# A change to a kernel

A Trainium2 kernel in Tile. Each change is traced through the code before it is run; then its result is given, and at the end why.

## The inputs

From the reference program:

~~~python
D_MODEL = 1024
BATCH = 1
SEQ = 512
DEPTH = 1
FOURIER_GROUPS = 4
FOURIER_WIDTH = D_MODEL // 2
FOURIER_GROUP_DIM = FOURIER_WIDTH // FOURIER_GROUPS
MLA_HEADS = 8
QK_NOPE_DIM = 64
QK_ROPE_DIM = 32
V_HEAD_DIM = (D_MODEL // 2) // MLA_HEADS
Q_LORA_RANK = 384
KV_LORA_RANK = 256
Q_BLOCK = 128
ROPE_THETA = 10000.0
D_FF = 2816
NORM_EPS = 1e-6
N_ADA = 9
W_IN_COLS = FOURIER_WIDTH + Q_LORA_RANK + KV_LORA_RANK + QK_ROPE_DIM + 2 * D_MODEL
SPLIT_1 = FOURIER_WIDTH
SPLIT_2 = SPLIT_1 + Q_LORA_RANK
SPLIT_3 = SPLIT_2 + KV_LORA_RANK
SPLIT_4 = SPLIT_3 + QK_ROPE_DIM
kernel_name = "hybrid_fourier_mla_macaron_adaln_encoder"
_drawn_inputs = setup_inputs
def setup_inputs(seed: int = 0) -> dict:
    key = jax.random.key(seed)
    ks = jax.random.split(key, 24)
    f32 = jnp.float32
    def w(k, shape, fan_in, gain=1.0):
        return (jax.random.normal(k, shape, f32) * (gain * fan_in ** -0.5)).astype(f32)
    def gain(k, shape):
        return 1.0 + 0.02 * jax.random.normal(k, shape, f32)
    L, D = DEPTH, D_MODEL
    x = jax.random.normal(ks[0], (BATCH, SEQ, D), f32)
    c = jax.random.normal(ks[1], (BATCH, D), f32)
    offs = jax.random.randint(ks[2], (BATCH, 1), 0, 1024, dtype=jnp.int32)
    positions = (offs + jnp.arange(SEQ, dtype=jnp.int32)[None, :]).astype(jnp.int32)
    return {
        "x": x,
        "c": c,
        "positions": positions,
        "ada_w": w(ks[3], (L, D, N_ADA * D), D, 0.2),
        "ada_b": 0.02 * jax.random.normal(ks[4], (L, N_ADA * D), f32),
        "ffn1_norm": gain(ks[5], (L, D)),
        "ffn1_w_gate": w(ks[6], (L, D, D_FF), D),
        "ffn1_w_up": w(ks[7], (L, D, D_FF), D),
        "ffn1_w_down": w(ks[8], (L, D_FF, D), D_FF),
        "mix_norm": gain(ks[9], (L, D)),
        "w_in": w(ks[10], (L, D, W_IN_COLS), D),
        "q_norm": gain(ks[11], (L, Q_LORA_RANK)),
        "w_q_up": w(ks[12], (L, Q_LORA_RANK, MLA_HEADS * (QK_NOPE_DIM + QK_ROPE_DIM)), Q_LORA_RANK),
        "kv_norm": gain(ks[13], (L, KV_LORA_RANK)),
        "w_kv_up": w(ks[14], (L, KV_LORA_RANK, MLA_HEADS * (QK_NOPE_DIM + V_HEAD_DIM)), KV_LORA_RANK),
        "w_fourier_out": w(ks[15], (L, FOURIER_WIDTH, D), FOURIER_WIDTH),
        "w_mla_out": w(ks[16], (L, MLA_HEADS * V_HEAD_DIM, D), MLA_HEADS * V_HEAD_DIM),
        "w_out": w(ks[17], (L, D, D), D),
        "ffn2_norm": gain(ks[18], (L, D)),
        "ffn2_w_gate": w(ks[19], (L, D, D_FF), D),
        "ffn2_w_up": w(ks[20], (L, D, D_FF), D),
        "ffn2_w_down": w(ks[21], (L, D_FF, D), D_FF),
        "final_norm": gain(ks[22], (D,)),
    }
def setup_inputs(seed=0):
    import zlib
    import numpy as np
    out = dict(_drawn_inputs(seed))
    spreads = {}
    factors = {'ada_b': 4.585,
     'ffn1_norm': 8.0,
     'mix_norm': 8.0,
     'q_norm': 8.0,
     'w_q_up': 8.0,
     'kv_norm': 8.0,
     'w_kv_up': 5.728,
     'w_mla_out': 5.274,
     'ffn2_norm': 64.0,
     'final_norm': 8.194}
    for name, (base, spread) in spreads.items():
        noise = np.random.default_rng([zlib.crc32(name.encode()), seed]).standard_normal(out[name].shape)
        drawn = base * np.exp(spread * noise) if base else spread * noise
        out[name] = __import__('jax').numpy.asarray(drawn.astype(out[name].dtype))
    for name, factor in factors.items():
        out[name] = (out[name] * factor).astype(out[name].dtype)
    return out
~~~

## The kernel

This version passes the check below.

~~~python
from contextlib import ExitStack
import numpy as np
import concourse.bass as bass
import concourse.tile as tile
from concourse import mybir
from concourse.masks import make_identity
from concourse._compat import with_exitstack
F32 = mybir.dt.float32
F32R = mybir.dt.float32r
I32 = mybir.dt.int32
AF = mybir.ActivationFunctionType
ALU = mybir.AluOpType
AX = mybir.AxisListType
PSUM = bass.MemoryType.PSUM
P = 128
D = 1024
S = 512
HALF = S // 2
DFF = 2816
NF = DFF // P
NC = D // P
NADA = 9
HEADS = 8
NOPE, ROPE, VD = 64, 32, 64
QR, KVR = 384, 256
FW = 512
NG = FW // P
EPS = 1e-6
SM_SCALE = float((NOPE + ROPE) ** -0.5)
PARTS = (6, 6, 6, 4)
SLOT = 1024
NSLOT = 28
NRAW = 5
NSPLIT = 6
LEAD = 3
SH1, SC1, G1, SH2, SC2, G2, SH3, SC3, G3 = range(9)
def _two_pi_parts():
    two_pi = 6.283185307179586476925286766559
    c1 = 6.28125
    c2 = float(np.float32(np.floor((two_pi - c1) * 2.0**20) / 2.0**20))
    c3 = float(np.float32(two_pi - c1 - c2 + 2.4492935982947064e-16))
    d = float(np.remainder(np.longdouble(2.0**13), np.longdouble("6.28318530717958647692528676655900577")))
    e = float(np.remainder(np.longdouble(2.0**22), np.longdouble("6.28318530717958647692528676655900577")))
    d = d - two_pi if d > np.pi else d
    e = e - two_pi if e > np.pi else e
    d1, e1 = np.round(d * 1024) / 1024, np.round(e * 1024) / 1024
    return (c1, c2, c3), (d1, d - d1), (e1, e - e1)
@with_exitstack
def encoder_layer(ctx: ExitStack, tc: tile.TileContext, a: dict):
    nc = tc.nc
    const = ctx.enter_context(tc.tile_pool(name="const", bufs=1))
    wpool = ctx.enter_context(tc.tile_pool(name="wpool", bufs=NRAW))
    flex = ctx.enter_context(tc.tile_pool(name="flex", bufs=NSLOT))
    tmp = ctx.enter_context(tc.tile_pool(name="tmp", bufs=2))
    ps = ctx.enter_context(tc.tile_pool(name="ps", bufs=4, space=PSUM))
    count = [0]
    def nm(base):
        count[0] += 1
        return f"{base}_{count[0]}"
    def pbank(tag="mm", bufs=6):
        return ps.tile([P, S], F32, tag=tag, name=nm("ps_" + tag), bufs=bufs)
    def slot():
        return flex.tile([P, 2, S], F32R, tag="f", name=nm("f"))
    def slot32():
        return flex.tile([P, 2, S], F32, tag="f", name=nm("g"))
    def fetch(src, n):
        raw = wpool.tile([P, SLOT], F32, tag="raw", name=nm("raw"))
        nc.sync.dma_start(raw[:, :n], src)
        return raw
    def split(raw, n, engine=nc.vector):
        hi = wpool.tile([P, SLOT], F32R, tag="hi", name=nm("hi"), bufs=NSPLIT)
        lo = wpool.tile([P, SLOT], F32R, tag="lo", name=nm("lo"), bufs=NSPLIT)
        nc.scalar.copy(hi[:, :n], raw[:, :n])
        engine.tensor_sub(lo[:, :n], raw[:, :n], hi[:, :n].bitcast(F32))
        return hi, lo
    def unit(src, n, engine=nc.vector):
        return split(fetch(src, n), n, engine)
    def mm3(out, lh, ll, rh, rl, first, last):
        nc.tensor.matmul(out, lhsT=lh, rhs=rh, start=first, stop=False)
        nc.tensor.matmul(out, lhsT=lh, rhs=rl, start=False, stop=False)
        nc.tensor.matmul(out, lhsT=ll, rhs=rh, start=False, stop=last)
    def split_to(hi, lo, src):
        nc.scalar.copy(hi, src)
        nc.vector.tensor_sub(lo, src, hi.bitcast(F32))
    ident = const.tile([P, P], F32, name="ident")
    ones = const.tile([P, P], F32, name="ones")
    nc.gpsimd.memset(ones, 1.0)
    first_table = const.tile([P, 1], F32, name="first_table")
    crow = slot32()[0:1]
    nc.sync.dma_start(crow, a["c"].rearrange("o (h t) -> o h t", h=2))
    x = [slot32() for _ in range(NC // 2)]
    def xs(c, lo=0, hi=S):
        return x[c // 2][:, c % 2, lo:hi]
    for i in range(NC // 2):
        nc.sync.dma_start(x[i], a["xT"][2 * i * P:2 * (i + 1) * P, :].rearrange("(c p) t -> p c t", p=P))
    make_identity(nc, ident)
    nhalf = const.tile([P, 2], F32, name="nhalf")
    nc.gpsimd.memset(nhalf, -0.5)
    cb = slot32()
    sq1 = [slot32() for _ in range(NC // 2)]
    acc1 = sq1[0][:, 0]
    mod = const.tile([P, 72], F32, name="mod")
    def ada_dot(j):
        raw = fetch(a["ada_w"][j], D)
        nc.vector.scalar_tensor_tensor(raw, raw, 1.0, cb.rearrange("p c t -> p (c t)"), op0=ALU.mult, op1=ALU.mult,
                                       accum_out=mod[:, j:j + 1])
    def inv_rms(sq, n, width, tag=("aux", 2)):
        R = pbank("aux", 2)
        los = range(0, width, HALF)
        tots, rs, dgs = [], [], []
        for lo in los:
            tot = pbank(*tag)
            for t in range(2):
                nc.tensor.matmul(tot[:, t:t + 1], lhsT=sq[:, lo + t * P:lo + (t + 1) * P], rhs=ones[:, 0:1],
                                 start=True, stop=True)
            tots.append(tot)
        for tot in tots:
            ms = tmp.tile([P, 2], F32, tag="ms", name=nm("ms"))
            nc.vector.tensor_scalar(ms, tot[:, :2], 1.0 / n, EPS, op0=ALU.mult, op1=ALU.add)
            r = tmp.tile([P, 2], F32, tag="r", name=nm("r"))
            nc.gpsimd.tensor_tensor(r, ms, nhalf, op=ALU.pow)
            rs.append(r)
        for r in rs:
            dg = tmp.tile([P, HALF], F32, tag="dg", name=nm("dg"))
            for t in range(2):
                nc.vector.tensor_scalar_mul(dg[:, t * P:(t + 1) * P], ident, r[:, t:t + 1])
            dgs.append(dg)
        for lo, dg in zip(los, dgs):
            nc.tensor.matmul(R[:, lo:lo + HALF], lhsT=ones, rhs=dg, start=True, stop=True)
        return R[:, :width]
    with tc.manual_schedule(engines={mybir.EngineType.DVE, mybir.EngineType.Activation}):
        nc.scalar.activation(first_table, ones[:, 0:1], AF.Silu)
        for i in range(NC // 2):
            for c in range(2):
                nc.scalar.activation(sq1[i][:, c], xs(2 * i + c), AF.Square)
            nc.vector.tensor_add(sq1[i][:, 0], sq1[i][:, 0], sq1[i][:, 1])
            if i:
                nc.vector.tensor_add(acc1, acc1, sq1[i][:, 0])
            if i < 2:
                p = pbank()
                nc.tensor.matmul(p, lhsT=ones[0:1, :], rhs=crow[:, i], start=True, stop=True)
                nc.scalar.activation(cb[:, i], p, AF.Silu)
        ada_dot(SC1 * NC)
        small = const.tile([P, a["small"].shape[1]], F32, name="small")
        nc.sync.dma_start(small, a["small"])
        R1 = inv_rms(acc1, D, S, ("mm", 6))
        ada_dot(SH1 * NC)
    o = 0
    cols = {}
    for name, n in (("ada_b", 72), ("n1", 8), ("nm", 8), ("n2", 8), ("nf", 8), ("qn", 3), ("kvn", 2),
                    ("freq", 1), ("phase", 1), ("sgn", 1)):
        cols[name] = small[:, o:o + n]
        o += n
    def ada_bias(j):
        nc.vector.tensor_add(mod[:, j:j + 1], mod[:, j:j + 1], cols["ada_b"][:, j:j + 1])
    def ada(j):
        ada_dot(j)
        ada_bias(j)
    def mod_of(block, c=None):
        return mod[:, block * NC:(block + 1) * NC] if c is None else mod[:, block * NC + c:block * NC + c + 1]
    G = {k: const.tile([P, NC], F32, name="G" + k) for k in ("1", "2", "3")}
    gate = {k: const.tile([P, NC], F32, name="gate" + k) for k in ("1", "3")}
    def make_G(key, norm, sc, c):
        nc.vector.scalar_tensor_tensor(G[key][:, c:c + 1], mod_of(sc, c), 1.0, cols[norm][:, c:c + 1],
                                       op0=ALU.add, op1=ALU.mult)
    class SumSq:
        def __init__(self, width):
            self.acc = tmp.tile([P, S], F32, tag="ssum", name=nm("ssum"))
            self.width, self.n = width, 0
        def add(self, src):
            w = self.width
            if self.n == 0:
                nc.scalar.activation(self.acc[:, :w], src, AF.Square)
            else:
                sq = tmp.tile([P, S], F32, tag="sq", name=nm("sq"))
                nc.scalar.activation(sq[:, :w], src, AF.Square)
                nc.vector.tensor_add(self.acc[:, :w], self.acc[:, :w], sq[:, :w])
            self.n += 1
    def scaled(c, lo, hi, R, key):
        t = tmp.tile([P, S], F32, tag="t", name=nm("t"))
        nc.vector.scalar_tensor_tensor(t[:, :hi - lo], xs(c, lo, hi), G[key][:, c:c + 1], R,
                                       op0=ALU.mult, op1=ALU.mult)
        return t[:, :hi - lo]
    def shifted(h, c, lo, hi, t, sh):
        nc.scalar.activation(h[c][:, 0, lo:hi], t, AF.Identity, bias=mod_of(sh, c))
        nc.vector.scalar_tensor_tensor(h[c][:, 1, lo:hi], t, mod_of(sh, c), h[c][:, 0, lo:hi].bitcast(F32),
                                       op0=ALU.add, op1=ALU.subtract)
    def make_h(h, lo, hi, ssq, key, sh):
        R = inv_rms(ssq.acc, D, hi - lo)
        for c in range(NC):
            shifted(h, c, lo, hi, scaled(c, lo, hi, R, key), sh)
    halves = ((0, HALF), (HALF, S))
    def ffn(h, wg, wu, wd, gk, lead, background, after):
        def hidden(pg, pu):
            sg = tmp.tile([P, S], F32, tag="sg", name=nm("sg"))
            nc.scalar.activation(sg, pg, AF.Silu)
            nc.vector.tensor_mul(sg, pu, sg)
            s = slot()
            split_to(s[:, 0], s[:, 1], sg)
            return s
        def products(f, w, out, lo, hi):
            for c in range(NC):
                cs = slice(c * P, (c + 1) * P)
                mm3(out[:, lo:hi], w[0][:, cs], w[1][:, cs], h[c][:, 0, lo:hi], h[c][:, 1, lo:hi],
                    c == 0, c == NC - 1)
        f0 = 0
        for pi, nk in enumerate(PARTS):
            act = []
            f = f0
            if pi == 0 and lead is not None:
                act += [hidden(*p) for p in lead()]
                f += LEAD
            elif pi == 0:
                w = [unit(t[i], D) for i in range(2) for t in (wg, wu)]
                out = [pbank() for _ in w]
                for lo, hi in halves:
                    for i in range(4):
                        products(f + i // 2, w[i], out[i], lo, hi)
                for i in range(2):
                    act.append(hidden(*out[2 * i:2 * i + 2]))
                f += 2
            for f in range(f, f0 + nk):
                g, u = unit(wg[f], D), unit(wu[f], D)
                pg, pu = pbank(), pbank()
                products(f, g, pg, 0, S)
                products(f, u, pu, 0, S)
                act.append(hidden(pg, pu))
                background()
            last = pi == len(PARTS) - 1
            if not last:
                for m in range(NC):
                    dh, dl = unit(wd[m, :, f0:f0 + nk, :], nk * P)
                    out = pbank()
                    for k in range(nk):
                        ks = slice(k * P, (k + 1) * P)
                        mm3(out, dh[:, ks], dl[:, ks], act[k][:, 0], act[k][:, 1], k == 0, k == nk - 1)
                    nc.vector.scalar_tensor_tensor(xs(m), out, gate[gk][:, m:m + 1], xs(m),
                                                   op0=ALU.mult, op1=ALU.add)
            else:
                units = []
                for m in range(0, NC, 2):
                    raw = wpool.tile([P, SLOT], F32, tag="raw", name=nm("raw"))
                    for j in range(2):
                        nc.sync.dma_start(raw[:, j * nk * P:(j + 1) * nk * P], wd[m + j, :, f0:f0 + nk, :])
                    units.append(split(raw, 2 * nk * P))
                for lo, hi in halves:
                    ssq = SumSq(hi - lo)
                    for m in range(NC):
                        dh, dl = units[m // 2]
                        out = pbank()
                        for k in range(nk):
                            ks = slice(((m % 2) * nk + k) * P, ((m % 2) * nk + k + 1) * P)
                            mm3(out[:, :hi - lo], dh[:, ks], dl[:, ks], act[k][:, 0, lo:hi], act[k][:, 1, lo:hi],
                                k == 0, k == nk - 1)
                        nc.vector.scalar_tensor_tensor(xs(m, lo, hi), out[:, :hi - lo], gate[gk][:, m:m + 1],
                                                       xs(m, lo, hi), op0=ALU.mult, op1=ALU.add)
                        ssq.add(xs(m, lo, hi))
                    after(lo, hi, ssq)
            f0 += nk
    h1 = [slot() for _ in range(NC)]
    def lead():
        out = [pbank() for _ in range(2 * LEAD)]
        for c in range(NC):
            if c:
                ada_dot(SC1 * NC + c)
                ada_dot(SH1 * NC + c)
            ada_bias(SC1 * NC + c)
            ada_bias(SH1 * NC + c)
            make_G("1", "n1", SC1, c)
            raw = fetch(a["lead"][c], 2 * LEAD * P)
            shifted(h1, c, 0, S, scaled(c, 0, S, R1, "1"), SH1)
            wh, wl = split(raw, 2 * LEAD * P, engine=nc.gpsimd)
            for w, part in ((wh, 0), (wh, 1), (wl, 0)):
                for i in range(2 * LEAD):
                    nc.tensor.matmul(out[i], lhsT=w[:, i * P:(i + 1) * P], rhs=h1[c][:, part],
                                     start=c == 0 and w is wh and part == 0, stop=c == NC - 1 and w is wl)
        return [out[2 * i:2 * i + 2] for i in range(LEAD)]
    half_pair = slot32()
    tq = [half_pair[:, 0], half_pair[:, 1]]
    table = slot32()[:, 0]
    smat = const.tile([64, P], F32, name="smat")
    def rope_tables():
        (c1, c2, c3), (d1, d2), (e1, e2) = _two_pi_parts()
        M0, M13, M22 = 1.5 * 2.0**23, 1.5 * 2.0**36, 1.5 * 2.0**45
        V = nc.vector
        ang, s1, s2 = slot32(), slot32(), slot32()
        A, B, C, E, F, H = ang[:, 0], ang[:, 1], s1[:, 0], s1[:, 1], s2[:, 0], s2[:, 1]
        nc.gpsimd.dma_start(smat, a["smat"])
        pos = tmp.tile([P, S], I32, tag="sg", name="pos")
        nc.gpsimd.dma_start(pos, a["positions"].broadcast_to([P, S]))
        yield
        V.tensor_copy(A, pos)
        V.tensor_scalar_mul(A, A, cols["freq"])
        V.tensor_scalar(B, A, M13, M13, op0=ALU.add, op1=ALU.subtract)
        yield
        V.tensor_sub(A, A, B)
        V.tensor_scalar(C, B, M22, M22, op0=ALU.add, op1=ALU.subtract)
        V.tensor_sub(B, B, C)
        yield
        V.tensor_scalar_mul(E, B, d2 * 2.0**-13)
        V.scalar_tensor_tensor(F, B, d1 * 2.0**-13, A, op0=ALU.mult, op1=ALU.add)
        V.scalar_tensor_tensor(A, C, e1 * 2.0**-22, F, op0=ALU.mult, op1=ALU.add)
        yield
        V.scalar_tensor_tensor(B, C, e2 * 2.0**-22, E, op0=ALU.mult, op1=ALU.add)
        V.tensor_scalar(C, A, float(1.0 / (2 * np.pi)), M0, op0=ALU.mult, op1=ALU.add)
        V.tensor_scalar(E, C, M0, None, op0=ALU.subtract)
        yield
        V.scalar_tensor_tensor(F, E, -c1, A, op0=ALU.mult, op1=ALU.add)
        V.scalar_tensor_tensor(A, E, -c2, F, op0=ALU.mult, op1=ALU.add)
        V.scalar_tensor_tensor(F, E, -c3, A, op0=ALU.mult, op1=ALU.add)
        yield
        V.tensor_add(A, F, B)
        V.tensor_scalar(C, A, cols["phase"], None, op0=ALU.add)
        V.tensor_scalar(E, C, float(np.pi), float(-2 * np.pi), op0=ALU.is_gt, op1=ALU.mult)
        yield
        V.tensor_add(F, C, E)
        V.tensor_scalar(H, F, 3.1415925, -3.1415925, op0=ALU.min, op1=ALU.max)
        nc.scalar.activation(table, H, AF.Sin, scale=cols["sgn"])
        yield
        nc.gpsimd.memset(tq[0][0:64], SM_SCALE)
        nc.gpsimd.memset(tq[1][64:128], SM_SCALE)
        V.tensor_scalar_mul(tq[0][64:128], table[64:128], SM_SCALE)
        V.tensor_scalar_mul(tq[1][0:64], table[0:64], SM_SCALE)
        yield
    def later_ada():
        for b, c in [(G1, c) for c in range(NC)] + [(b, c) for c in range(NC) for b in (SC2, SH2)] + \
                [(b, c) for b in (G2, SC3, SH3, G3) for c in range(NC)]:
            ada(b * NC + c)
            if b in (SC2, SC3):
                make_G("2" if b == SC2 else "3", "nm" if b == SC2 else "n2", b, c)
            if b in (G1, G3):
                k = "1" if b == G1 else "3"
                nc.vector.tensor_scalar_mul(gate[k][:, c:c + 1], mod_of(b, c), 0.5)
            yield
    ada_steps, rope_steps = later_ada(), rope_tables()
    calls = [0]
    def background():
        calls[0] += 1
        for _ in range(3 if calls[0] <= 3 else 2):
            next(ada_steps, None)
        if calls[0] >= 6:
            next(rope_steps, None)
    h2 = [slot() for _ in range(NC)]
    ffn(h1, a["wg1"], a["wu1"], a["wd1"], "1", lead, background,
        lambda lo, hi, ssq: make_h(h2, lo, hi, ssq, "2", SH2))
    xd = a["xd"]
    for i in range(NC // 2):
        nc.gpsimd.dma_start(xd[i], x[i])
    def in_weights(i):
        return unit(a["win"][i], D)
    def in_products(w, out, lo, hi):
        for c in range(NC):
            cs = slice(c * P, (c + 1) * P)
            mm3(out[:, lo:hi], w[0][:, cs], w[1][:, cs], h2[c][:, 0, lo:hi], h2[c][:, 1, lo:hi], c == 0, c == NC - 1)
    def in_chunk(i):
        w, out = in_weights(i), pbank()
        in_products(w, out, 0, S)
        return out
    I_KV, I_Q, I_U, I_GA, I_GB = 1, 3, 6, 10, 18
    w4 = [in_weights(i) for i in range(4)]
    o4 = [pbank() for _ in w4]
    for lo, hi in halves:
        for w, out in zip(w4, o4):
            in_products(w, out, lo, hi)
    K = [slot() for _ in range(2)]
    kt = tmp.tile([P, S], F32, tag="sg", name="kt")
    nc.vector.tensor_mul(kt[0:64], o4[0][0:64], table[0:64])
    lat = []
    kv_sq, q_sq = SumSq(S), SumSq(S)
    def keep(p, sq):
        t = slot32()
        nc.scalar.copy(t[:, 0], p)
        sq.add(t[:, 0])
        lat.append(t)
    keep(o4[1], kv_sq)
    keep(o4[2], kv_sq)
    keep(o4[3], q_sq)
    keep(in_chunk(I_Q + 1), q_sq)
    def latent(ts, sq, rank, norm):
        R = inv_rms(sq.acc, rank, S)
        for i, t in enumerate(ts):
            nc.vector.scalar_tensor_tensor(t[:, 1], t[:, 0], cols[norm][:, i:i + 1], R, op0=ALU.mult, op1=ALU.mult)
            s = slot()
            split_to(s[:, 0], s[:, 1], t[:, 1])
            yield s
    pkr = pbank()
    nc.tensor.matmul(pkr, lhsT=smat, rhs=kt[0:64], start=True, stop=True)
    split_to(K[0][64:128, 0], K[0][64:128, 1], pkr[64:128])
    split_to(K[1][0:64, 0], K[1][0:64, 1], pkr[0:64])
    kvl = list(latent(lat[:2], kv_sq, KVR, "kvn"))
    keep(in_chunk(I_Q + 2), q_sq)
    uf = []
    def fourier_in(g):
        p = in_chunk(I_U + g)
        t = tmp.tile([P, S], F32, tag="sg", name=nm("u"))
        nc.scalar.copy(t, p)
        eo = tmp.tile([P, S], F32, tag="sg", name=nm("eo"))
        nc.vector.tensor_add(eo[:, :HALF], t[:, :HALF], t[:, HALF:])
        nc.vector.tensor_sub(eo[:, HALF:], t[:, :HALF], t[:, HALF:])
        s = slot()
        split_to(s[:, 0], s[:, 1], eo)
        uf.append(s)
        next(ada_steps, None)
    fourier_in(0)
    ql = list(latent(lat[2:], q_sq, QR, "qn"))
    for g in range(1, NG):
        fourier_in(g)
    ga = [slot32() for _ in range(NC // 2)]
    gb = [slot32() for _ in range(NC // 2)]
    def gate_chunk(m):
        p = in_chunk(I_GA + m)
        nc.scalar.activation((ga if m < NC else gb)[m % NC // 2][:, m % 2], p, AF.Sigmoid)
        next(ada_steps, None)
    gate_chunk(0)
    csh, csl = unit(a["cs"], 2 * P)
    td = [unit(a["td"][s], SLOT) for s in range(2)]
    yf = []
    for g in range(NG):
        po = pbank()
        abs_ = []
        for s in range(2):
            p = pbank()
            for j in range(2):
                rs = slice(s * HALF + j * P, s * HALF + (j + 1) * P)
                mm3(p[:, j * HALF:(j + 1) * HALF], uf[g][:, 0, rs], uf[g][:, 1, rs], csh[:, :HALF], csl[:, :HALF],
                    True, True)
            ab = slot()
            split_to(ab[:, 0], ab[:, 1], p)
            abs_.append(ab)
        gate_chunk(1 + g)
        for s in range(2):
            n = 0
            for j in range(2):
                for part in range(2):
                    rs = slice(j * HALF + part * P, j * HALF + (part + 1) * P)
                    ts_ = slice(n * HALF, (n + 1) * HALF)
                    mm3(po[:, s * HALF:(s + 1) * HALF], abs_[s][:, 0, rs], abs_[s][:, 1, rs],
                        td[s][0][:, ts_], td[s][1][:, ts_], n == 0, n == 3)
                    n += 1
        y = slot()
        yv = y.rearrange("p h (m s) -> p h s m", s=2)
        pv = po.rearrange("p (s m) -> p s m", s=2)
        nc.scalar.copy(yv[:, 0], pv)
        nc.vector.tensor_sub(yv[:, 1], pv, yv[:, 0].bitcast(F32))
        yf.append(y)
    for m in range(1 + NG, 2 * NC):
        gate_chunk(m)
    for _ in ada_steps:
        pass
    v = []
    def make_values(hv):
        vw = unit(a["wv"][hv], S)
        v.append([slot() for _ in range(2)])
        for j2 in range(2):
            p = pbank()
            for j in range(2):
                js = slice((2 * j2 + j) * P, (2 * j2 + j + 1) * P)
                for k in range(2):
                    ks = slice(k * HALF, (k + 1) * HALF)
                    mm3(p[:, j * HALF:(j + 1) * HALF], kvl[k][:, 0, js], kvl[k][:, 1, js], vw[0][:, ks], vw[1][:, ks],
                        k == 0, k == 1)
            t = v[hv][j2].rearrange("p j (r d) -> p (j r) d", d=4 * VD)
            p = p.rearrange("p (r d) -> p r d", d=2 * VD)
            for src, hi, lo in ((p[:, :, :VD], t[:, :, :VD], t[:, :, VD:2 * VD]),
                                (p[:, :, VD:], t[:, :, 3 * VD:], t[:, :, 2 * VD:3 * VD])):
                split_to(hi, lo, src)
    def values(hd, j):
        cs = slice(j % 2 * S + hd % 4 * P, j % 2 * S + (hd % 4 + 1) * P)
        return v[hd // 4][j // 2].rearrange("p j n -> p (j n)")[:, cs]
    def keys(pair):
        w = unit(a["wk"][pair], 2 * P, nc.gpsimd)
        p = pbank()
        for k in range(2):
            ks = slice(k * P, (k + 1) * P)
            mm3(p, w[0][:, ks], w[1][:, ks], kvl[k][:, 0], kvl[k][:, 1], k == 0, k == 1)
        split_to(K[0][0:64, 0], K[0][0:64, 1], p[0:64])
        return p
    def odd_keys(p):
        split_to(K[1][64:128, 0], K[1][64:128, 1], p[64:128])
    def queries(hd):
        par = hd % 2
        w = unit(a["wq"][hd], 3 * P, nc.gpsimd)
        p = pbank()
        for k in range(3):
            ks = slice(k * P, (k + 1) * P)
            mm3(p, w[0][:, ks], w[1][:, ks], ql[k][:, 0], ql[k][:, 1], k == 0, k == 2)
        qt = tmp.tile([P, S], F32, tag="sg", name=nm("qt"))
        nc.vector.tensor_mul(qt, p, tq[par])
        q = slot()
        split_to(q[:, 0], q[:, 1], qt)
        return q
    class Head:
        def __init__(self, hd, q):
            self.hd, self.q = hd, q
            self.st = tmp.tile([P, 12], F32, tag="st", name=nm("st"), bufs=3)
            pr = [slot32() for _ in range(2)]
            self.pr = [pr[c // 2][:, c % 2] for c in range(4)]
            self.pts = []
        def scores(self, c):
            kh, kl = K[self.hd % 2][:, 0], K[self.hd % 2][:, 1]
            st, pr, js = self.st, self.pr[c], slice(c * P, (c + 1) * P)
            sc = pbank()
            mm3(sc, self.q[:, 0, js], self.q[:, 1, js], kh, kl, True, True)
            nc.vector.tensor_reduce(st[:, c:c + 1], sc, axis=AX.X, op=ALU.max, negate=True)
            nc.scalar.activation(pr, sc, AF.Exp, bias=st[:, c:c + 1], accum_out=st[:, 4 + c:5 + c])
            nc.vector.reciprocal(st[:, 8 + c:9 + c], st[:, 4 + c:5 + c])
            nc.gpsimd.tensor_scalar(pr, pr, st[:, 8 + c:9 + c], 1.0, op0=ALU.mult, op1=ALU.mult)
        def turned(self, j):
            if j == 0:
                self.po = pbank()
            pp = pbank("aux", 2)
            for c in range(4):
                nc.tensor.transpose(pp[:, c * P:(c + 1) * P], self.pr[c][:, j * P:(j + 1) * P], ident)
            s = slot()
            split_to(s[:, 0], s[:, 1], pp)
            self.pts.append(s)
        def product(self, j):
            w = values(self.hd, j)
            for part in range(2):
                nc.tensor.matmul(self.po, lhsT=w, rhs=self.pts[j][:, part], start=j == 0 and part == 0,
                                 stop=j == 3 and part == 1)
        def out(self):
            par, pair = self.hd % 2, self.hd // 2
            if par == 0:
                oat.append(slot())
            rows, other = slice(par * 64, par * 64 + 64), slice(64 - par * 64, 128 - par * 64)
            t = tmp.tile([P, S], F32, tag="t", name=nm("o"))
            nc.scalar.copy(t[rows], self.po[other])
            nc.vector.tensor_add(t[rows], self.po[rows], t[rows])
            split_to(oat[pair][rows, 0], oat[pair][rows, 1], t[rows])
    oat = []
    def fourier_out(m):
        wh, wl = unit(a["wfo"][m], NG * P)
        out = pbank()
        for k in range(NG):
            ks = slice(k * P, (k + 1) * P)
            mm3(out, wh[:, ks], wl[:, ks], yf[k][:, 0], yf[k][:, 1], k == 0, k == NG - 1)
        nc.vector.tensor_mul(ga[m // 2][:, m % 2], out, ga[m // 2][:, m % 2])
    def ya(m):
        return ga[m // 2][:, m % 2]
    for m in range(4):
        fourier_out(m)
    make_values(0)
    odd_keys(keys(0))
    first = Head(0, queries(0))
    fourier_out(4)
    fourier_out(5)
    for c in range(4):
        first.scores(c)
    q_next = [queries(1)]
    fourier_out(6)
    fourier_out(7)
    def attention():
        head = first
        for hd in range(HEADS):
            after = Head(hd + 1, q_next[0]) if hd + 1 < HEADS else None
            for j in range(4):
                if after:
                    after.scores(j)
                head.turned(j)
                if j:
                    head.product(j - 1)
                if j == 0 and hd + 2 < HEADS:
                    q_next[0] = queries(hd + 2)
                if j == 2 and hd == 2:
                    make_values(1)
                if j == 1 and hd + 2 < HEADS and hd % 2 == 0:
                    kp = keys(hd // 2 + 1)
            if hd + 2 < HEADS and hd % 2 == 0:
                odd_keys(kp)
            head.product(3)
            head.out()
            head = after
    attention()
    x2 = [slot32() for _ in range(NC // 2)]
    x[:] = x2
    for i in range(NC // 2):
        nc.gpsimd.dma_start(x[i], xd[i])
    ym = []
    for m in range(NC):
        wh, wl = unit(a["wmo"][m], 4 * P)
        out = pbank()
        for k in range(4):
            ks = slice(k * P, (k + 1) * P)
            mm3(out, wh[:, ks], wl[:, ks], oat[k][:, 0], oat[k][:, 1], k == 0, k == 3)
        t = tmp.tile([P, S], F32, tag="sg", name=nm("yb"))
        nc.vector.tensor_mul(t, out, gb[m // 2][:, m % 2])
        nc.gpsimd.tensor_add(t, t, ya(m))
        s = slot()
        split_to(s[:, 0], s[:, 1], t)
        ym.append(s)
    for m in range(NC):
        wh, wl = unit(a["wout"][m, :, 0:4, :], 4 * P)
        out = pbank()
        for k in range(4):
            ks = slice(k * P, (k + 1) * P)
            mm3(out, wh[:, ks], wl[:, ks], ym[k][:, 0], ym[k][:, 1], k == 0, k == 3)
        nc.vector.scalar_tensor_tensor(xs(m), out, mod_of(G2, m), xs(m), op0=ALU.mult, op1=ALU.add)
    units = []
    for m in range(0, NC, 2):
        raw = wpool.tile([P, SLOT], F32, tag="raw", name=nm("raw"))
        for j in range(2):
            nc.sync.dma_start(raw[:, j * 4 * P:(j + 1) * 4 * P], a["wout"][m + j, :, 4:8, :])
        units.append(split(raw, SLOT))
    h3 = [slot() for _ in range(NC)]
    for lo, hi in halves:
        ssq = SumSq(hi - lo)
        for m in range(NC):
            wh, wl = units[m // 2]
            out = pbank()
            for k in range(4):
                ks = slice(((m % 2) * 4 + k) * P, ((m % 2) * 4 + k + 1) * P)
                mm3(out[:, :hi - lo], wh[:, ks], wl[:, ks], ym[4 + k][:, 0, lo:hi], ym[4 + k][:, 1, lo:hi],
                    k == 0, k == 3)
            nc.vector.scalar_tensor_tensor(xs(m, lo, hi), out[:, :hi - lo], mod_of(G2, m), xs(m, lo, hi),
                                           op0=ALU.mult, op1=ALU.add)
            ssq.add(xs(m, lo, hi))
        make_h(h3, lo, hi, ssq, "3", SH3)
    def final(lo, hi, ssq):
        R = inv_rms(ssq.acc, D, hi - lo)
        for m in range(NC):
            nc.vector.scalar_tensor_tensor(xs(m, lo, hi), xs(m, lo, hi), cols["nf"][:, m:m + 1], R,
                                           op0=ALU.mult, op1=ALU.mult)
            if m % 2:
                nc.sync.dma_start(a["out"][lo // HALF, m // 2], x[m // 2][:, :, lo:hi])
    ffn(h3, a["wg2"], a["wu2"], a["wd2"], "3", None, lambda: None, final)
def _units(w, cols=None):
    w = w if cols is None else w[:, cols]
    k, m = w.shape
    return np.ascontiguousarray(w.reshape(k // P, P, m // P, P).transpose(2, 1, 0, 3))
def _chunks(v):
    return np.ascontiguousarray(v.reshape(-1, P).T)
def _constants():
    f32 = np.float32
    row = np.arange(P) % 64
    i = (np.arange(P) % 16).astype(f32)
    freq = (f32(1) / np.power(10000.0, (i * f32(2) / f32(ROPE)).astype(np.float64)).astype(f32)).astype(f32)
    phase = np.where(row < 32, f32(np.pi / 2), f32(0)).astype(f32)
    sgn = np.where((row >= 32) & (row < 48), f32(-1), f32(1)).astype(f32)
    smat = (np.arange(64)[:, None] % 32 == np.arange(P)[None, :] % 32).astype(f32)
    n = np.arange(P)
    ang = 2 * np.pi * ((n[:, None] * n[None, :]) % P) / P
    cs = np.concatenate([np.cos(ang), np.sin(ang)], axis=1).astype(f32)
    td = np.zeros((2, P, 4, HALF))
    for s in range(2):
        for j in range(2):
            t = j * P + np.arange(P)[:, None]
            k = 2 * np.arange(HALF)[None, :] + s
            ang = 2 * np.pi * ((t * k) % S) / S
            td[s, :, 2 * j] = np.cos(ang) / 256
            td[s, :, 2 * j + 1] = -np.sin(ang) / 256
    return freq, phase, sgn, smat, cs, td.reshape(2, P, 4 * HALF).astype(f32)
def kernel(**inputs):
    import concourse.bacc as bacc
    from concourse.bass_utils import run_bass_kernel_spmd
    v = {k: np.asarray(t) for k, t in inputs.items()}
    freq, phase, sgn, smat, cs, td = _constants()
    s1, s2, s3, s4 = FW, FW + QR, FW + QR + KVR, FW + QR + KVR + ROPE
    rot = np.arange(s3, s4)
    swap = np.concatenate([rot[16:], rot[:16]])
    rope = np.concatenate([rot, swap])
    win_cols = np.concatenate([rope, rope, np.arange(s2, s3), np.arange(s1, s2), np.arange(0, s1),
                               np.arange(s4, s4 + 2 * D)])
    q_cols, k_cols, v_cols = [], [], []
    for h in range(HEADS):
        q0, k0 = h * (NOPE + ROPE), h * (NOPE + VD)
        nope = np.arange(q0, q0 + NOPE)
        r = np.arange(q0 + NOPE, q0 + NOPE + ROPE)
        r = np.concatenate([r, r[16:], r[:16]])
        q_cols += [nope, r] if h % 2 == 0 else [r, nope]
        k_cols.append(np.arange(k0, k0 + NOPE))
        v_cols.append(np.arange(k0 + NOPE, k0 + NOPE + VD))
    q_cols, k_cols, v_cols = map(np.concatenate, (q_cols, k_cols, v_cols))
    small = np.concatenate([
        _chunks(v["ada_b"][0]), _chunks(v["ffn1_norm"][0]), _chunks(v["mix_norm"][0]), _chunks(v["ffn2_norm"][0]),
        _chunks(v["final_norm"]), _chunks(v["q_norm"][0]), _chunks(v["kv_norm"][0]),
        freq[:, None], phase[:, None], sgn[:, None]], axis=1)
    arrays = {
        "small": small,
        "c": v["c"],
        "positions": v["positions"],
        "xT": v["x"][0].T,
        "ada_w": v["ada_w"][0].T.reshape(NADA * NC, P, D),
        "wg1": _units(v["ffn1_w_gate"][0]), "wu1": _units(v["ffn1_w_up"][0]), "wd1": _units(v["ffn1_w_down"][0]),
        "wg2": _units(v["ffn2_w_gate"][0]), "wu2": _units(v["ffn2_w_up"][0]), "wd2": _units(v["ffn2_w_down"][0]),
        "lead": np.concatenate([v[f"ffn1_w_{k}"][0][:, f * P:(f + 1) * P] for f in range(LEAD) for k in ("gate", "up")],
                               axis=1).reshape(NC, P, 2 * LEAD * P),
        "win": _units(v["w_in"][0], win_cols),
        "wq": _units(v["w_q_up"][0], q_cols),
        "wk": _units(v["w_kv_up"][0], k_cols),
        "wv": v["w_kv_up"][0][:, v_cols].reshape(2, P, 2, HALF).transpose(2, 1, 0, 3).reshape(2, P, S),
        "wfo": _units(v["w_fourier_out"][0]),
        "wmo": _units(v["w_mla_out"][0]),
        "wout": _units(v["w_out"][0]),
        "smat": smat, "cs": cs, "td": td,
    }
    arrays = {f"in_{k}": np.ascontiguousarray(t) for k, t in arrays.items()}
    nc = bacc.Bacc("TRN2", target_bir_lowering=False, num_devices=1)
    args = {}
    for k, t in arrays.items():
        args[k[3:]] = nc.dram_tensor(k, t.shape, mybir.dt.from_np(t.dtype), kind="ExternalInput").ap()
    args["out"] = nc.dram_tensor("out_y", (2, NC // 2, P, 2, HALF), F32, kind="ExternalOutput").ap()
    args["xd"] = nc.dram_tensor("x_kept", (NC // 2, P, 2, S), F32, kind="Internal").ap()
    with tile.TileContext(nc) as tc:
        encoder_layer(tc, args)
    r = run_bass_kernel_spmd(nc, [arrays], core_ids=[0])
    y = np.asarray(r.results[0]["out_y"])
    return np.ascontiguousarray(y.transpose(0, 4, 1, 3, 2).reshape(S, D))[None]
~~~

## The check

Each version is built for the chip and then run in the instruction-level simulator with its race detector on. The run must end, and the outputs must be finite and agree with the reference within bounds. A version can fail by a data race, a semaphore race, a deadlock, NaN or inf, wrong values, a read of memory that it has not written, or a refusal by the build. The simulator fills memory that was never written with NaN and refuses most reads of bytes that still belong to an earlier tile. Tile gives a tile its slot at its first write; tiles of one tag take their slots in the order in which the code first writes them, while other ready work may be reordered; a deadlock over slots is found when the kernel is built.

## Change 1, to the kernel above

~~~diff
--- before.py
+++ after.py
@@ -29,7 +29,8 @@
 SM_SCALE = float((NOPE + ROPE) ** -0.5)
 PARTS = (6, 6, 6, 4)
 SLOT = 1024
-NSLOT = 28
+NSLOT = 30
+FILL = (0, 1, 1, 4)
 NRAW = 5
 NSPLIT = 6
 LEAD = 3
@@ -79,9 +80,9 @@
         nc.tensor.matmul(out, lhsT=lh, rhs=rh, start=first, stop=False)
         nc.tensor.matmul(out, lhsT=lh, rhs=rl, start=False, stop=False)
         nc.tensor.matmul(out, lhsT=ll, rhs=rh, start=False, stop=last)
-    def split_to(hi, lo, src):
+    def split_to(hi, lo, src, engine=nc.vector):
         nc.scalar.copy(hi, src)
-        nc.vector.tensor_sub(lo, src, hi.bitcast(F32))
+        engine.tensor_sub(lo, src, hi.bitcast(F32))
     ident = const.tile([P, P], F32, name="ident")
     ones = const.tile([P, P], F32, name="ones")
     nc.gpsimd.memset(ones, 1.0)
@@ -164,18 +165,17 @@
         nc.vector.scalar_tensor_tensor(G[key][:, c:c + 1], mod_of(sc, c), 1.0, cols[norm][:, c:c + 1],
                                        op0=ALU.add, op1=ALU.mult)
     class SumSq:
-        def __init__(self, width):
-            self.acc = tmp.tile([P, S], F32, tag="ssum", name=nm("ssum"))
-            self.width, self.n = width, 0
-        def add(self, src):
-            w = self.width
-            if self.n == 0:
-                nc.scalar.activation(self.acc[:, :w], src, AF.Square)
+        def __init__(self):
+            self.acc = None
+        def add(self, src, sq=None):
+            if sq is None:
+                tag = "sq" if self.acc is not None else "ssum"
+                sq = tmp.tile([P, HALF], F32, tag=tag, name=nm(tag))
+            nc.scalar.activation(sq, src, AF.Square)
+            if self.acc is None:
+                self.acc = sq
             else:
-                sq = tmp.tile([P, S], F32, tag="sq", name=nm("sq"))
-                nc.scalar.activation(sq[:, :w], src, AF.Square)
-                nc.vector.tensor_add(self.acc[:, :w], self.acc[:, :w], sq[:, :w])
-            self.n += 1
+                nc.vector.tensor_add(self.acc, self.acc, sq)
     def scaled(c, lo, hi, R, key):
         t = tmp.tile([P, S], F32, tag="t", name=nm("t"))
         nc.vector.scalar_tensor_tensor(t[:, :hi - lo], xs(c, lo, hi), G[key][:, c:c + 1], R,
@@ -244,7 +244,7 @@
                         nc.sync.dma_start(raw[:, j * nk * P:(j + 1) * nk * P], wd[m + j, :, f0:f0 + nk, :])
                     units.append(split(raw, 2 * nk * P))
                 for lo, hi in halves:
-                    ssq = SumSq(hi - lo)
+                    ssq = SumSq()
                     for m in range(NC):
                         dh, dl = units[m // 2]
                         out = pbank()
@@ -366,11 +366,11 @@
     kt = tmp.tile([P, S], F32, tag="sg", name="kt")
     nc.vector.tensor_mul(kt[0:64], o4[0][0:64], table[0:64])
     lat = []
-    kv_sq, q_sq = SumSq(S), SumSq(S)
+    kv_sq, q_sq = SumSq(), SumSq()
     def keep(p, sq):
         t = slot32()
         nc.scalar.copy(t[:, 0], p)
-        sq.add(t[:, 0])
+        sq.add(t[:, 0], t[:, 1])
         lat.append(t)
     keep(o4[1], kv_sq)
     keep(o4[2], kv_sq)
@@ -487,38 +487,40 @@
         qt = tmp.tile([P, S], F32, tag="sg", name=nm("qt"))
         nc.vector.tensor_mul(qt, p, tq[par])
         q = slot()
-        split_to(q[:, 0], q[:, 1], qt)
+        split_to(q[:, 0], q[:, 1], qt, nc.gpsimd)
         return q
     class Head:
-        def __init__(self, hd, q):
-            self.hd, self.q = hd, q
+        def __init__(self, hd):
+            self.hd, self.q, self.pt = hd, queries(hd), [None, None]
             self.st = tmp.tile([P, 12], F32, tag="st", name=nm("st"), bufs=3)
-            pr = [slot32() for _ in range(2)]
-            self.pr = [pr[c // 2][:, c % 2] for c in range(4)]
-            self.pts = []
         def scores(self, c):
+            if c % 2 == 0:
+                self.pair = slot32()
             kh, kl = K[self.hd % 2][:, 0], K[self.hd % 2][:, 1]
-            st, pr, js = self.st, self.pr[c], slice(c * P, (c + 1) * P)
+            st, pr, js = self.st, self.pair[:, c % 2], slice(c * P, (c + 1) * P)
             sc = pbank()
             mm3(sc, self.q[:, 0, js], self.q[:, 1, js], kh, kl, True, True)
             nc.vector.tensor_reduce(st[:, c:c + 1], sc, axis=AX.X, op=ALU.max, negate=True)
             nc.scalar.activation(pr, sc, AF.Exp, bias=st[:, c:c + 1], accum_out=st[:, 4 + c:5 + c])
             nc.vector.reciprocal(st[:, 8 + c:9 + c], st[:, 4 + c:5 + c])
-            nc.gpsimd.tensor_scalar(pr, pr, st[:, 8 + c:9 + c], 1.0, op0=ALU.mult, op1=ALU.mult)
-        def turned(self, j):
-            if j == 0:
+            self.scaled = nc.gpsimd.tensor_scalar(pr, pr, st[:, 8 + c:9 + c], 1.0, op0=ALU.mult, op1=ALU.mult)
+            return pr
+        def turned(self, c, pr):
+            if c == 0:
                 self.po = pbank()
+            if c % 2 == 0:
+                self.pt[c // 2] = [slot().rearrange("p a (b t) -> p (a b) t", b=2) for _ in range(2)]
             pp = pbank("aux", 2)
-            for c in range(4):
-                nc.tensor.transpose(pp[:, c * P:(c + 1) * P], self.pr[c][:, j * P:(j + 1) * P], ident)
-            s = slot()
-            split_to(s[:, 0], s[:, 1], pp)
-            self.pts.append(s)
-        def product(self, j):
-            w = values(self.hd, j)
-            for part in range(2):
-                nc.tensor.matmul(self.po, lhsT=w, rhs=self.pts[j][:, part], start=j == 0 and part == 0,
-                                 stop=j == 3 and part == 1)
+            for j in range(4):
+                nc.tensor.transpose(pp[:, j * P:(j + 1) * P], pr[:, j * P:(j + 1) * P], ident)
+            ts = slice(c % 2 * P, (c % 2 + 1) * P)
+            split_to(self.pt[c // 2][0][:, :, ts], self.pt[c // 2][1][:, :, ts], pp.rearrange("p (j t) -> p j t", j=4))
+        def product(self, c2):
+            for j in range(4):
+                w = values(self.hd, j)
+                for part in range(2):
+                    nc.tensor.matmul(self.po[:, c2 * HALF:(c2 + 1) * HALF], lhsT=w, rhs=self.pt[c2][part][:, j],
+                                     start=j == 0 and part == 0, stop=j == 3 and part == 1)
         def out(self):
             par, pair = self.hd % 2, self.hd // 2
             if par == 0:
@@ -527,7 +529,7 @@
             t = tmp.tile([P, S], F32, tag="t", name=nm("o"))
             nc.scalar.copy(t[rows], self.po[other])
             nc.vector.tensor_add(t[rows], self.po[rows], t[rows])
-            split_to(oat[pair][rows, 0], oat[pair][rows, 1], t[rows])
+            split_to(oat[pair][rows, 0], oat[pair][rows, 1], t[rows], nc.vector if self.hd == HEADS - 1 else nc.gpsimd)
     oat = []
     def fourier_out(m):
         wh, wl = unit(a["wfo"][m], NG * P)
@@ -538,44 +540,44 @@
         nc.vector.tensor_mul(ga[m // 2][:, m % 2], out, ga[m // 2][:, m % 2])
     def ya(m):
         return ga[m // 2][:, m % 2]
-    for m in range(4):
-        fourier_out(m)
+    fo = iter(range(NC))
+    def fill(n=1):
+        for m in [m for _, m in zip(range(n), fo)]:
+            fourier_out(m)
+    fill(FILL[0])
     make_values(0)
     odd_keys(keys(0))
-    first = Head(0, queries(0))
-    fourier_out(4)
-    fourier_out(5)
-    for c in range(4):
-        first.scores(c)
-    q_next = [queries(1)]
-    fourier_out(6)
-    fourier_out(7)
-    def attention():
-        head = first
-        for hd in range(HEADS):
-            after = Head(hd + 1, q_next[0]) if hd + 1 < HEADS else None
-            for j in range(4):
-                if after:
-                    after.scores(j)
-                head.turned(j)
-                if j:
-                    head.product(j - 1)
-                if j == 0 and hd + 2 < HEADS:
-                    q_next[0] = queries(hd + 2)
-                if j == 2 and hd == 2:
-                    make_values(1)
-                if j == 1 and hd + 2 < HEADS and hd % 2 == 0:
-                    kp = keys(hd // 2 + 1)
-            if hd + 2 < HEADS and hd % 2 == 0:
+    heads = [Head(0)]
+    fill(FILL[1])
+    weights = [heads[0].scores(c) for c in range(2)]
+    fill(FILL[2])
+    for hd in range(HEADS):
+        for c in range(4):
+            n, nc_ = divmod(4 * hd + c + 2, 4)
+            if n < HEADS:
+                weights.append(heads[n].scores(nc_))
+            heads[hd].turned(c, weights.pop(0))
+            if c == 0 and hd + 1 < HEADS:
+                heads.append(Head(hd + 1))
+            if c % 2 == 0 and (hd or c):
+                heads[hd if c else hd - 1].product(0 if c else 1)
+            if c == 0 and hd:
+                heads[hd - 1].out()
+            if hd % 2 == 0 and c == 2 and hd + 2 < HEADS:
+                kp = keys(hd // 2 + 1)
+            if hd % 2 == 1 and c == 1 and hd + 1 < HEADS:
                 odd_keys(kp)
-            head.product(3)
-            head.out()
-            head = after
-    attention()
-    x2 = [slot32() for _ in range(NC // 2)]
-    x[:] = x2
-    for i in range(NC // 2):
-        nc.gpsimd.dma_start(x[i], xd[i])
+            if hd == 3 and c == 1:
+                make_values(1)
+            if c % FILL[3] == 1:
+                fill()
+    last = heads[-1]
+    last.product(1)
+    last.out()
+    x[:] = [slot32() for _ in range(NC // 2)]
+    with tc.issue_after(last.scaled.ins):
+        for i in range(NC // 2):
+            nc.gpsimd.dma_start(x[i], xd[i])
     ym = []
     for m in range(NC):
         wh, wl = unit(a["wmo"][m], 4 * P)
@@ -604,7 +606,7 @@
         units.append(split(raw, SLOT))
     h3 = [slot() for _ in range(NC)]
     for lo, hi in halves:
-        ssq = SumSq(hi - lo)
+        ssq = SumSq()
         for m in range(NC):
             wh, wl = units[m // 2]
             out = pbank()
~~~

### Trace

1. Hunks in order.
   - NSLOT goes 28→30 (flex tag "f"); FILL is new.
   - `split_to` gains `engine`.
   - SumSq: tags "ssum" and "sq" shrink to [P, HALF]; a caller may supply the square buffer.
   - `keep` passes `t[:, 1]` as that buffer.
   - `queries` subtracts on GpSimd.
   - Head: probabilities are allocated per pair of query chunks; `turned` goes by query chunk into two [P,4,256] tiles; `product` writes half of `po`.
   - `out` subtracts on GpSimd except for the last head.
   - The attention loop is rewritten, with `fill`, moved `keys`, `odd_keys` and `make_values`.
   - x reloads sit under `tc.issue_after`.

2. Space, in bytes per partition.
   - flex: 30·4096 = 122880.
   - wpool: raw 5·4096, hi 6·4096, lo 6·4096 = 69632.
   - tmp: dg, ssum and sq 2·1024 each = 6144; t and sg 2·2048 each = 8192; ms and r 4·32; st 3·64. Total 14656.
   - const: ident, ones and smat 1536; mod 288; small 112 columns = 448; eight small tiles (first_table, nhalf, three G, two gate) at most 256. About 2528.
   - Sum about 209700, against 208 KiB = 212992 by the Trainium skill's SBUF page. It fits by roughly 3 KiB. PSUM stays at 6+2 banks.

3. SumSq. In `keep`, chunk 0 has `acc` None, so Square writes `lat[0][:, 1]` and that becomes `acc`. Chunk 1 squares into `lat[1][:, 1]` and is added in. Does `latent` overwrite `acc` too early? `R = inv_rms(sq.acc, rank, S)` runs at the generator's first step, before `t[:, 1]` is written; Tile orders that write after the matmul reads. q uses lat[2..4] in the same way. The tmp variant is only called with `xs(m, lo, hi)`, 256 wide, which matches HALF. Closed.

4. GpSimd operands. `queries` passes `qt`, q hi and q lo, all SBUF; `out` passes `t[rows]` and `oat`, SBUF. `turned` reads `pp` from PSUM but keeps the default `nc.vector`. The rule that GpSimd cannot access PSUM is kept. An F32R output of a GpSimd subtraction already appears in `split`.

5. Index algebra. For query chunk c, `transpose(pp[:, j*P..], pr[:, j*P..])` gives key-in-block on partitions and (j, t) on the free axis. `pp.rearrange("p (j t) -> p j t", j=4)` is [128,4,128]. The target [P,2,512] becomes [P,4,256], with strides 512 and 256 merging; `ts` selects 128 of 256. After c=0 and 1 all 256 columns are written, hi and lo. `pt[c2][part][:, j]` is [128,256], contracted against `values(hd, j)` for key block j. Result columns are c2·256 onwards, as `po` expects.

6. Does the second group's start damage the first? `product(0)` finishes all eight matmuls with its stop before `product(1)` starts. The PSUM page says first_mm clears bits and not data over the bank; nothing adds to columns 0..255 afterwards. Each half starts once and `out` reads only after both. The finished half survives.

7. Pipeline. `weights` starts with scores (0,0) and (0,1). Step hd=0,c=0 pushes (0,2) and pops (0,0). Step hd=3,c=2 pushes (4,0) and pops (3,2). Step hd=7,c=2 has n=8, no push, pops (7,2). Head(hd+1) exists from c=0, before its first score at c=2. At c=0 with hd>0, `heads[hd-1].product(1)` follows the previous turned(3). `zip(range(n), fo)` stops on the range first, so no chunk is lost: 1+1 fills, then one at each c=1, all eight by hd=5. `ya` is used later.

8. K reuse. `keys` overwrites K[0] at even hd, c=2; the last even-head read is scores(hd,3), pushed at c=1. `odd_keys` overwrites K[1] at odd hd, c=1, after scores(hd,3) in the same iteration. The next users are scores(hd+2,0) at (hd+1, c=2), written later in both cases. `make_values(1)` at (3,1) precedes head 4's product at (4,2). No read is early.

9. Can flex slots deadlock? Held throughout the first heads: K 2, kvl 2, ql 3, tq 1, ga 4, gb 4, yf 4, v[0] 2 = 22. Dynamic: pairs A and B, pt 2+2, q up to 2, plus oat.
   - hd=0 peaks at 29 (c=2: 22 + B0, A1, q1, pt 4).
   - hd=1,c=0 reaches 22+8 = 30 at q2.
   - hd=2,c=0 wants a 31st for q3 (oat[0] is alive). It waits for head 1's product(1), which needs only pt already written.
   - hd=3,c=1 adds v[1]: 24 + oat 2 + B3 + pt0 2 + q4 = 30.
   - c=2: A4 waits for product(0) of head 3, fed by turned(0) and turned(1), both older. Then pt1 lo waits for B3, freed by turned(3)'s transposes, which need the other aux bank and no flex slot.
   - hd=4,c=0: B4 waits for head 3's product(1), which frees four.

10. Does engine order close a cycle there? At (4,0), Exp into B4 waits on product(1), while `queries(5)` in between needs an ACT weight copy. Tile orders other ready work ahead of an unallocated first write, and product(1) depends on neither B4 nor q5. No release depends on a later slot of tag "f", so no cycle is forced. At hd=4,c=2 pt1 lo waits on product(0), again older data; afterwards kvl, yf and ql retire.

11. PSUM banks: `po` takes its bank at product(0). Live together at most: two po, kp, one or two sc, one projection. Each transient is freed by ACT or DVE reads; six suffice. `kp` is read at the next odd c=1 without needing a flex slot.

12. x reload: `issue_after(last.scaled.ins)` names the GpSimd scaling of scores(7,3), traced before, and the DMAs are on GpSimd. The edge points backwards, so by itself it closes no cycle of dependencies. The reads of `xd` keep their tracked dependence on the stores. Whether the returned object has `.ins` is not shown by the printed lines.

13. Weighing. No wrong index, illegal operand or early overwrite emerged. The riskiest access is pt1 lo at hd=3,c=2 with all 30 slots held; turned(3)'s transposes of B3 close it, needing no slot. A build-time deadlock is the main remaining possibility, and a pass is the forecast.

Verdict before the run: it passes the check (chance of passing: 80 in 100).

### Result

The version passed the check.

## Why change 1 passed

A near version deadlocked:

~~~text
DeadlockException: Deadlock detected!
Tile f_853_5022 (needed by I-5023, InstTensorCopy from kernel.py::83) is waiting for a slot of tag 'f' of pool 'flex' (bufs=30); all of that tag's slots are held by f_516_3235, f_517_3236, f_536_3314, f_537_3318, f_560_3423, f_561_3427, f_562_3431, f_619_3706, f_630_3790, f_641_3875, f_652_3960, f_714_4391, f_715_4392, f_779_4695, f_820_4861, f_834_4921, f_835_4922, f_845_4999, g_32_165, g_587_3563, g_588_3564, g_589_3565, g_590_3566, g_591_3567, g_592_3568, g_593_3569, g_594_3570, g_809_4824, g_810_4825, g_848_5006.
[cut]
~~~

From that version to this one (the hunks that bear on the fault; one other is left out):

~~~diff
--- before.py
+++ after.py
@@ -490,13 +491,12 @@
         return q
     class Head:
-        def __init__(self, hd, q):
-            self.hd, self.q = hd, q
+        def __init__(self, hd):
+            self.hd, self.q, self.pt = hd, queries(hd), [None, None]
             self.st = tmp.tile([P, 12], F32, tag="st", name=nm("st"), bufs=3)
-            pr = [slot32() for _ in range(2)]
-            self.pr = [pr[c // 2][:, c % 2] for c in range(4)]
-            self.pts = []
         def scores(self, c):
+            if c % 2 == 0:
+                self.pair = slot32()
             kh, kl = K[self.hd % 2][:, 0], K[self.hd % 2][:, 1]
-            st, pr, js = self.st, self.pr[c], slice(c * P, (c + 1) * P)
+            st, pr, js = self.st, self.pair[:, c % 2], slice(c * P, (c + 1) * P)
             sc = pbank()
             mm3(sc, self.q[:, 0, js], self.q[:, 1, js], kh, kl, True, True)
@@ -504,19 +504,22 @@
             nc.scalar.activation(pr, sc, AF.Exp, bias=st[:, c:c + 1], accum_out=st[:, 4 + c:5 + c])
             nc.vector.reciprocal(st[:, 8 + c:9 + c], st[:, 4 + c:5 + c])
-            nc.gpsimd.tensor_scalar(pr, pr, st[:, 8 + c:9 + c], 1.0, op0=ALU.mult, op1=ALU.mult)
-        def turned(self, j):
-            if j == 0:
+            self.scaled = nc.gpsimd.tensor_scalar(pr, pr, st[:, 8 + c:9 + c], 1.0, op0=ALU.mult, op1=ALU.mult)
+            return pr
+        def turned(self, c, pr):
+            if c == 0:
                 self.po = pbank()
+            if c % 2 == 0:
+                self.pt[c // 2] = [slot().rearrange("p a (b t) -> p (a b) t", b=2) for _ in range(2)]
             pp = pbank("aux", 2)
-            for c in range(4):
-                nc.tensor.transpose(pp[:, c * P:(c + 1) * P], self.pr[c][:, j * P:(j + 1) * P], ident)
-            s = slot()
-            split_to(s[:, 0], s[:, 1], pp)
-            self.pts.append(s)
-        def product(self, j):
-            w = values(self.hd, j)
-            for part in range(2):
-                nc.tensor.matmul(self.po, lhsT=w, rhs=self.pts[j][:, part], start=j == 0 and part == 0,
-                                 stop=j == 3 and part == 1)
+            for j in range(4):
+                nc.tensor.transpose(pp[:, j * P:(j + 1) * P], pr[:, j * P:(j + 1) * P], ident)
+            ts = slice(c % 2 * P, (c % 2 + 1) * P)
+            split_to(self.pt[c // 2][0][:, :, ts], self.pt[c // 2][1][:, :, ts], pp.rearrange("p (j t) -> p j t", j=4))
+        def product(self, c2):
+            for j in range(4):
+                w = values(self.hd, j)
+                for part in range(2):
+                    nc.tensor.matmul(self.po[:, c2 * HALF:(c2 + 1) * HALF], lhsT=w, rhs=self.pt[c2][part][:, j],
+                                     start=j == 0 and part == 0, stop=j == 3 and part == 1)
         def out(self):
             par, pair = self.hd % 2, self.hd // 2
@@ -542,41 +545,38 @@
         for m in [m for _, m in zip(range(n), fo)]:
             fourier_out(m)
-    fill(2)
+    fill(FILL[0])
     make_values(0)
     odd_keys(keys(0))
-    first = Head(0, queries(0))
-    fill(1)
-    for c in range(4):
-        first.scores(c)
-    q_next = [queries(1)]
-    fill(1)
-    def attention():
-        head = first
-        for hd in range(HEADS):
-            after = Head(hd + 1, q_next[0]) if hd + 1 < HEADS else None
-            for j in range(4):
-                if after:
-                    after.scores(j)
-                head.turned(j)
-                if j:
-                    head.product(j - 1)
-                if j == 0 and hd + 2 < HEADS:
-                    q_next[0] = queries(hd + 2)
-                if j == 3:
-                    fill()
-                if j == 2 and hd == 2:
-                    make_values(1)
-                if j == 1 and hd + 2 < HEADS and hd % 2 == 0:
-                    kp = keys(hd // 2 + 1)
-            if hd + 2 < HEADS and hd % 2 == 0:
+    heads = [Head(0)]
+    fill(FILL[1])
+    weights = [heads[0].scores(c) for c in range(2)]
+    fill(FILL[2])
+    for hd in range(HEADS):
+        for c in range(4):
+            n, nc_ = divmod(4 * hd + c + 2, 4)
+            if n < HEADS:
+                weights.append(heads[n].scores(nc_))
+            heads[hd].turned(c, weights.pop(0))
+            if c == 0 and hd + 1 < HEADS:
+                heads.append(Head(hd + 1))
+            if c % 2 == 0 and (hd or c):
+                heads[hd if c else hd - 1].product(0 if c else 1)
+            if c == 0 and hd:
+                heads[hd - 1].out()
+            if hd % 2 == 0 and c == 2 and hd + 2 < HEADS:
+                kp = keys(hd // 2 + 1)
+            if hd % 2 == 1 and c == 1 and hd + 1 < HEADS:
                 odd_keys(kp)
-            head.product(3)
-            head.out()
-            head = after
-    attention()
-    x2 = [slot32() for _ in range(NC // 2)]
-    x[:] = x2
-    for i in range(NC // 2):
-        nc.gpsimd.dma_start(x[i], xd[i])
+            if hd == 3 and c == 1:
+                make_values(1)
+            if c % FILL[3] == 1:
+                fill()
+    last = heads[-1]
+    last.product(1)
+    last.out()
+    x[:] = [slot32() for _ in range(NC // 2)]
+    with tc.issue_after(last.scaled.ins):
+        for i in range(NC // 2):
+            nc.gpsimd.dma_start(x[i], xd[i])
     ym = []
     for m in range(NC):
~~~

The tightest place is the 30 slots of tag "f". The near version also had `bufs=30`. By the creation order in its code, its held list is likely: K 2, kvl 2, ql 3, yf 4, v 4, `oat` 2, q 1, `half_pair` 1, `ga` and `gb` 8, g_809 and g_810 (head 3's `pr`) and g_848 (half of head 4's). That makes 30.

f_853 is then head 3's first `pts` tile, written by the copy in `split_to`. Both `pr` slots are read up to the last key block: `self.pr[c][:, j * P:(j + 1) * P]` for every c. turned(2) and turned(3) need aux banks, of which there are two, and each bank waits for a copy into a new slot. The q tile is read by head 4's later scores, whose PSUM banks come after `po`'s first write in product(0), and that reads f_853. Nothing can be freed.

The new code takes `self.pair = slot32()` for two query chunks, and `turned(c, pr)` reads one chunk whole. The two aux banks therefore let both transposes of a pair finish without a new slot. At hd=3, c=2 all 30 are held again; product(0) frees two, for the next pair and pt1 hi, and turned(3)'s transposes free the old pair for pt1 lo. That a first write waits for a slot, in code order within a tag, is the stated Tile rule; the message shows the wait.

On a chip. No chip run of this version is shown, and a pass in the simulator leaves that open.

The trace in hindsight. The forecast was right, and step 9's hd=3, c=2 count with "freed by turned(3)'s transposes" decided it.

Step 9's "head 3's product(1), which frees four" holds: it is the last reader of pt1's two and, by `v[hd // 4]`, of v[0]'s two. 26 remain, and B4, pt0 hi, pt0 lo and q5 fill 30.

Step 10 is false in "No release depends on a later slot of tag "f"": K[1] is released after scores(7,3), whose matmuls read q7, a later slot.

Step 2 is false in "eight small tiles": its list has seven, at most 224 bytes, so const is 2496 and the sum 209664.

Step 12's `.ins` doubt rested on unseen lines; the pass settles it, along with the open slot-deadlock doubt.

To carry over. When attention tiles in a slot-limited tag are regrouped, list the slots held at the tightest head and check that, for each tile that waits, some held one has a last reader that needs neither a new slot of that tag nor a PSUM bank that only a waiting copy frees.
